# A change to a kernel

A Trainium2 kernel in raw Bass for eight cores. Each change is traced through the code before it is run; then its result is given, and at the end why.

## The inputs

From the reference program:

~~~python
D_MODEL = 1024
BATCH = 1
SEQ = 1024
DEPTH = 1
CHUNK = 64
LEFT_CHUNKS = 8
BAND_CHUNKS = LEFT_CHUNKS + 1
BAND = BAND_CHUNKS * CHUNK
MAX_REL = 128
N_REL = (CHUNK - 1) + MAX_REL + 1
CONV_WIDTH = D_MODEL // 2
CONV_KERNEL = 31
ATT_HEADS = 8
ATT_HEAD_DIM = 64
ATT_WIDTH = ATT_HEADS * ATT_HEAD_DIM
MEM_LEN = 256
MEM_HEADS = 4
MEM_HEAD_DIM = 128
MEM_WIDTH = MEM_HEADS * MEM_HEAD_DIM
N_BRANCHES = 3
D_FF = 2816
EPS = 1e-6
MASK_VALUE = -1e30
COL_CONV = 2 * CONV_WIDTH
COL_ATT = 3 * ATT_WIDTH
COL_MEM = MEM_WIDTH
COL_GATE = N_BRANCHES * D_MODEL
IN_COLS = COL_CONV + COL_ATT + COL_MEM + COL_GATE
kernel_name = "chunk_causal_hybrid_conformer_block"
_drawn_inputs = setup_inputs
def setup_inputs(seed: int = 0) -> dict:
    key = jax.random.key(seed)
    ks = jax.random.split(key, 24)
    L = DEPTH
    def nrm(k, shape, scale):
        return jax.random.normal(k, shape, jnp.float32) * scale
    def gain(k, shape):
        return 1.0 + nrm(k, shape, 0.05)
    return {
        "x": nrm(ks[0], (BATCH, SEQ, D_MODEL), 1.0),
        "mem": nrm(ks[1], (BATCH, MEM_LEN, D_MODEL), 1.0),
        "ffn1_norm": gain(ks[2], (L, D_MODEL)),
        "ffn1_w_up": nrm(ks[3], (L, D_MODEL, 2 * D_FF), D_MODEL ** -0.5),
        "ffn1_w_down": nrm(ks[4], (L, D_FF, D_MODEL), D_FF ** -0.5),
        "mix_norm": gain(ks[5], (L, D_MODEL)),
        "mem_norm": gain(ks[6], (L, D_MODEL)),
        "w_in": nrm(ks[7], (L, D_MODEL, IN_COLS), D_MODEL ** -0.5),
        "b_gate": nrm(ks[8], (L, N_BRANCHES * D_MODEL), 0.1),
        "conv_dw_w": nrm(ks[9], (L, CONV_KERNEL, CONV_WIDTH), CONV_KERNEL ** -0.5),
        "conv_dw_b": nrm(ks[10], (L, CONV_WIDTH), 0.02),
        "conv_ln_g": gain(ks[11], (L, CONV_WIDTH)),
        "conv_ln_b": nrm(ks[12], (L, CONV_WIDTH), 0.02),
        "conv_w_pw": nrm(ks[13], (L, CONV_WIDTH, D_MODEL), CONV_WIDTH ** -0.5),
        "att_rel_bias": nrm(ks[14], (L, ATT_HEADS, N_REL), 0.5),
        "att_w_o": nrm(ks[15], (L, ATT_WIDTH, D_MODEL), ATT_WIDTH ** -0.5),
        "mem_w_kv": nrm(ks[16], (L, D_MODEL, 2 * MEM_WIDTH), D_MODEL ** -0.5),
        "mem_w_o": nrm(ks[17], (L, MEM_WIDTH, D_MODEL), MEM_WIDTH ** -0.5),
        "w_out": nrm(ks[18], (L, D_MODEL, D_MODEL), D_MODEL ** -0.5),
        "ffn2_norm": gain(ks[19], (L, D_MODEL)),
        "ffn2_w_up": nrm(ks[20], (L, D_MODEL, 2 * D_FF), D_MODEL ** -0.5),
        "ffn2_w_down": nrm(ks[21], (L, D_FF, D_MODEL), D_FF ** -0.5),
        "final_norm": gain(ks[22], (D_MODEL,)),
    }
def setup_inputs(seed=0):
    import zlib
    import numpy as np
    out = dict(_drawn_inputs(seed))
    spreads = {}
    factors = {'mix_norm': 2.825,
     'mem_norm': 8.0,
     'b_gate': 4.669,
     'conv_dw_b': 15.666,
     'conv_ln_g': 10.698,
     'conv_ln_b': 29.339,
     'ffn2_norm': 3.012}
    for name, (base, spread) in spreads.items():
        noise = np.random.default_rng([zlib.crc32(name.encode()), seed]).standard_normal(out[name].shape)
        drawn = base * np.exp(spread * noise) if base else spread * noise
        out[name] = __import__('jax').numpy.asarray(drawn.astype(out[name].dtype))
    for name, factor in factors.items():
        out[name] = (out[name] * factor).astype(out[name].dtype)
    return out
~~~

## The kernel

This version passes the check below. Parts that the changes do not touch are left out, as marked.

~~~python
from contextlib import ExitStack
import concourse.bass as bass
from concourse import mybir
F32 = mybir.dt.float32
F32R = mybir.dt.float32r
ALU = mybir.AluOpType
ACT = mybir.ActivationFunctionType
AX = mybir.AxisListType
CORES = 8
P = 128
SEQ = 1024
OWN = SEQ // CORES
CHUNK = 64
BACK = 8 * CHUNK
LOC = BACK + OWN
HN = LOC // 2
LT = LOC // P
D = 1024
KT = D // P
D_FF = 2816
GROUPS = D_FF // (2 * P)
CONV = 512
CT = CONV // P
# ... lines 24 to 36 left out
BANK = 512
# ... lines 38 to 40 left out
TAP_AT = HALO - (TAPS - 1)
UNIT = 1024
# ... lines 43 to 52 left out
U_OUT = U_MIX + 12
U_FFN2 = U_OUT + 8
UNITS = U_FFN2 + 6 * GROUPS
# ... lines 56 to 61 stand in the diff
PIECE = UNIT // 2
SUMS = 4
WEIGHT_SUMS = (((1, 0), "add", (1, 1)), ((1, 1),), ((0, 0), "add", (0, 1)), ((0, 0),),
               ((0, 0), "add", (1, 1)), ((1, 0), "subtract", (0, 0)), ((0, 1), "subtract", (1, 1)))
ROW_SUMS = (((0, 0),), ((1, 0), "subtract", (0, 0)), ((1, 1),), ((0, 1), "subtract", (1, 1)),
            ((0, 0), "add", (1, 1)), ((0, 1), "add", (0, 0)), ((1, 0), "add", (1, 1)))
# ... lines 68 to 78 left out
for _g in range(1, GROUPS):
    STEPS += [("up", _g, j) for j in range(UPS)] + [("down", _g - 1, d) for d in range(KT)]
STEPS += [("down", GROUPS - 1, d) for d in range(KT)]
ALL_PIECES = [(kind, g, 2 * (i // 4) + h if kind == "down" else i) for kind, g, i in STEPS
              if kind == "up" or i % 4 == 0 for h in range(2 if kind == "down" else 1)]
WARM_UP = 12
# ... lines 85 to 92 stand in the diff
N_PAR = C_LNB + CT
MEM_AT = tuple(range(2, 2 + KT))
MEM_ITEMS = MH // 2
# ... lines 96 to 100 left out
MIX_BANK = (1, 2, 0, 3, 4, 5)
# ... lines 102 to 107 left out
def down_unit(base, g, c):
    return base + (6 * g + 8 + c if g < GROUPS - 1 else 6 * g + 4 + c)
# ... lines 110 to 142 left out
def program(nc, a, y_out):
    bias_rows = nc.dram_tensor("bias_rows", (HEADS, P, LOC), F32, kind="Internal").ap()
    with ExitStack() as ctx:
        def sem(name):
            return ctx.enter_context(nc.semaphore(name))
        at = [(nc.sbuf_base + 31) // 32 * 32]
        def size(shape):
            n = 4
            for s in shape[1:]:
                n *= s
            return (n + 31) // 32 * 32
        def place(name, shape, dt, offset):
            return nc.alloc_sbuf_tensor_at(name, shape, dt, offset=offset)
        def fixed(name, shape, dt=F32):
            o = at[0]
            at[0] += size(shape)
            assert at[0] <= nc.sbuf_usable_end
            return place(name, shape, dt, o)
        def region(n):
            o = at[0]
            at[0] += n
            assert at[0] <= nc.sbuf_usable_end
            here = [o]
            def inside(name, shape, dt=F32):
                t = place(name, shape, dt, here[0])
                here[0] += size(shape)
                assert here[0] <= o + n, name
                return t
            def again():
                here[0] = o
                return inside
            return again
        params = fixed("params", [P, N_PAR])
        ones = fixed("ones", [P, P])
        ident = fixed("ident", [P, P])
        eps = fixed("eps", [P, 1])
# ... lines 179 to 185 stand in the diff
        into = raw_region()
        into("f_raw", [P, F_RAW, UNIT])
        mem_tok = into("mem_tok", [P, MT, D])
        hi_region, lo_region = region(size([P, CUT, UNIT])), region(size([P, CUT, UNIT]))
        w_hi = hi_region()("w_hi", [P, CUT, UNIT], F32R)
        w_lo = lo_region()("w_lo", [P, CUT, UNIT], F32R)
        into = hi_region()
        f_hi, sums_a = into("f_hi", [P, F_CUT, PIECE], F32R), into("sums_a", [P, SUMS // 2, PIECE])
        into = lo_region()
# ... lines 195 to 200 left out
        into = h_region()
        s_hi = into("s_hi", [P, STRASSEN, KT // 2, HN], F32R)
        s_lo = into("s_lo", [P, STRASSEN, KT // 2, HN], F32R)
        into = h_region()
        h_hi, h_lo = into("h_hi", [P, KT, LOC], F32R), into("h_lo", [P, KT, LOC], F32R)
        gates = into("gates", [P, 3 * D])
        x_tok = into("x_tok", [P, D])
        g_ffn2, g_fin = into("g_ffn2", [P, D]), into("g_fin", [P, D])
# ... lines 209 to 215 stand in the diff
        q_tok, mq_tok = into("q_tok", [P, BANK]), into("mq_tok", [P, BANK])
        conv_in = into("conv_in", [P, CT, CROWS])
        qt, mqt = into("qt", [P, PAIRS, P]), into("mqt", [P, MH, P])
        glu_sig = into("glu_sig", [P, 2, CROWS])
        conv = into("conv", [P, CT, P])
        conv_tok = into("conv_tok", [P, CONV])
        om_hi, om_lo = into("om_hi", [P, MH, P], F32R), into("om_lo", [P, MH, P], F32R)
        into = x_region()
        into("before_conv", [P, 4 * BANK + CT * CROWS])
        bias_2 = into("bias_2", [P, LOC])
        into = x_region()
# ... lines 227 to 241 left out
        gained = place("gained", [P, KT, LOC], F32, both_hid_at)
        vals = hid_regions[0]()("vals", [P, LT, BANK])
        keys = hid_regions[1]()("keys", [P, PAIRS, LOC])
        into = hid_regions[1]()
        yt = into("yt", [P, KT // 2, P])
        yt_hi, yt_lo = into("yt_hi", [P, KT // 2, P], F32R), into("yt_lo", [P, KT // 2, P], F32R)
        into = hid_regions[0]()
        y, y_part, h2 = into("y", [P, D]), into("y_part", [P, BANK]), into("h2", [P, D])
        junk = hid_regions[0]()("junk", [P, D])
        act_region = region(4 * size([P, LOC]))
        into = act_region()
        up_gate, up_value = into("up_gate", [P, 2, LOC]), into("up_value", [P, 2, LOC])
        into = act_region()
        sq_sum, std, rstd = into("sq_sum", [P, LOC]), into("std", [P, LOC]), into("rstd", [P, LOC])
        into = act_region()
        squared = [into(f"squared{i}", [P, 2, LOC]) for i in range(2)]
        diagonal = act_region()("diagonal", [P, LOC])
        into = act_region()
        bias, probs = into("bias", [P, 2, LOC]), into("probs", [P, 2, LOC])
        into = act_region()
# ... lines 262 to 264 left out
        into = memt_region()
# ... lines 266 to 268 left out
        into = memt_region()
        pt = [into(f"pt{i}", [P, 2, LOC]) for i in range(2)]
        o_hi, o_lo = into("o_hi", [P, PAIRS, P], F32R), into("o_lo", [P, PAIRS, P], F32R)
        into = memt_region()
        hid2 = into("hid2", [P, 2, 2 * P])
        hid2t_hi = into("hid2t_hi", [P, 2, 2, P], F32R)
        hid2t_lo = into("hid2t_lo", [P, 2, 2, P], F32R)
        out = into("out", [P, D])
        ps = ctx.enter_context(nc.psum_tensor("ps", [P, 8 * BANK], F32))
        ps_banks = ps[:].rearrange("p (b c) -> p b c", b=8)
        def bank(b):
            return ps[:, b * BANK:(b + 1) * BANK]
        def halves(b):
            return ps_banks[:, b:b + 2, 0:HN]
        def split(t):
            return t.rearrange("p (i c) -> p i c", i=2)
# ... lines 285 to 293 stand in the diff
        gate_scaled, value_scaled = sem("gate_scaled"), sem("value_scaled")
        row_sum_done, s_hi_done, s_lo_done = sem("row_sum_done"), sem("s_hi_done"), sem("s_lo_done")
        mem_loaded, gates_loaded, mask_loaded, gains_loaded = (
            sem("mem_loaded"), sem("gates_loaded"), sem("mask_loaded"), sem("gains_loaded"))
        bias_loaded = [sem(f"bias_loaded{i}") for i in range(BIASES)]
        rows_stored, y_stored = sem("rows_stored"), sem("y_stored")
        sq_done, sum_done, total_done, std_done = sem("sq_done"), sem("sum_done"), sem("total_done"), sem("std_done")
        row_rcp_done, spread_done, rstd_spread = sem("row_rcp_done"), sem("spread_done"), sem("rstd_spread")
        rstd_done, scaled_done, h_hi_done, h_lo_done = (
            sem("rstd_done"), sem("scaled_done"), sem("h_hi_done"), sem("h_lo_done"))
        first_done, add_done = sem("first_done"), sem("add_done")
        silu_done, prod_done, hid_hi_done, hid_lo_done = (
            sem("silu_done"), sem("prod_done"), sem("hid_hi_done"), sem("hid_lo_done"))
        hid_lo_first = sem("hid_lo_first")
        down_done, acc_done = sem("down_done"), sem("acc_done")
        mem_sq_done, mem_std_done, mem_rstd_done, mem_scaled = (
            sem("mem_sq_done"), sem("mem_std_done"), sem("mem_rstd_done"), sem("mem_scaled"))
        mem_hi_done, mem_lo_done = sem("mem_hi_done"), sem("mem_lo_done")
        mk_out, mv_out, k_out, v_out = sem("mk_out"), sem("mv_out"), sem("k_out"), sem("v_out")
        x_turned, x_tok_done = sem("x_turned"), sem("x_tok_done")
        glu_sig_done, conv_in_done, tap_done, conv_turned = (
            sem("glu_sig_done"), sem("conv_in_done"), sem("tap_done"), sem("conv_turned"))
        ln_sum_done, ln_mean_done, ln_sq_done, ln_std_done = (
            sem("ln_sum_done"), sem("ln_mean_done"), sem("ln_sq_done"), sem("ln_std_done"))
        ln_rstd_done, ln_done, ln_turned, ct_done = (
            sem("ln_rstd_done"), sem("ln_done"), sem("ln_turned"), sem("ct_done"))
        ct_hi_done, ct_lo_done = sem("ct_hi_done"), sem("ct_lo_done")
        q_out, q_turned, qt_out = sem("q_out"), sem("q_turned"), sem("qt_out")
        bias_masked, qk_done, max_done, exp_done = sem("bias_masked"), sem("qk_done"), sem("max_done"), sem("exp_done")
        rcp_done, norm_done, p_turned, pt_out = sem("rcp_done"), sem("norm_done"), sem("p_turned"), sem("pt_out")
        pv_done, o_hi_done, o_lo_done = sem("pv_done"), sem("o_hi_done"), sem("o_lo_done")
        logits_done, sig_done, y_part_done, y_done = (
            sem("logits_done"), sem("sig_done"), sem("y_part_done"), sem("y_done"))
        y_turned, yt_done, yt_hi_done, yt_lo_done = (
            sem("y_turned"), sem("yt_done"), sem("yt_hi_done"), sem("yt_lo_done"))
        res_done, res_sq_done, res_sum_done, res_std_done, res_rstd_done = (
            sem("res_done"), sem("res_sq_done"), sem("res_sum_done"), sem("res_std_done"), sem("res_rstd_done"))
        h2_done, h2_turned, h2t_hi_done, h2t_lo_done = (
            sem("h2_done"), sem("h2_turned"), sem("h2t_hi_done"), sem("h2t_lo_done"))
# ... lines 333 to 340 stand in the diff
            i = raw_slot(u)[0]
            return in_two(w_raw[:, i, :]) if i < RAW else w_wide[:, 2 * (i - RAW):2 * (i - RAW) + 2, 0:PIECE]
        def lo_wait(engine, u):
# ... lines 344 to 391 left out
            ops.tensor_tensor(hid_lo[g % 2][:, t, :], hidden(g, t), hid_hi[g % 2][:, t, :].bitcast(F32),
                              ALU.subtract).then_inc(done, 1)
        block = ctx.enter_context(nc.Block())
# ... lines 395 to 401 stand in the diff
                elif kind == "up":
                    part, tile = i % 2, 1 - i // 2
                    sp.wait_ge(f_sum_done, sum_index(g, UPS - 2 + part) + 1)
                    sp.wait_ge(f_lo_done, piece_up(g, 2 * (3 if tile else 2) + part) + 1)
                else:
                    sp.wait_ge(f_lo_done, piece_down(g, i, 1) + 1)
            f_units = {}
# ... lines 409 to 419 stand in the diff
                if f >= F_RAW:
                    unit_used(*f_units[f - F_RAW])
                sp.dma_start(w_raw[:, f % F_RAW, :], a["weights"][f]).then_inc(w_loaded[f % F_RAW], 16)
            for u in range(UNITS):
                if U_WIDE <= u < U_MIX + 2 * RAW:
                    sp.wait_ge(w_used, U_GATE + (u - U_WIDE) * 3 // 4)
                slot, before = raw_slot(u)
                if before is not None and is_cut(before):
                    lo_wait(sp, before)
                elif before is not None:
                    sp.wait_ge(w_used, before + 1)
                elif slot < F_RAW:
                    unit_used(*f_units[F_UNITS - F_RAW + slot])
                elif slot < RAW:
# ... lines 434 to 440 stand in the diff
            nc.gpsimd.memset(eps[:], EPS).then_inc(const_ready, 1)
            nc.gpsimd.memset(ones[:], 1.0).then_inc(const_ready, 1)
# ... lines 443 to 446 left out
            hidden_at = {piece_up(g + 1, 1): g for g in range(1, GROUPS - 1)}
# ... lines 448 to 457 left out
        def _(pe):
            def step(dst, stationary, moving, start, stop):
                (sh, sl), (mh, ml) = stationary, moving
                nc.tensor.matmul(dst, sh, mh, start=start, stop=False)
                nc.tensor.matmul(dst, sh, ml, start=False, stop=False)
                return nc.tensor.matmul(dst, sl, mh, start=False, stop=stop)
            def both(hi, lo, *at):
                return hi[at], lo[at]
            ALL = slice(None)
            def weight(u, at_col, width):
                s = (ALL, u % CUT, slice(at_col, at_col + width))
                return both(w_hi, w_lo, *s)
# ... lines 470 to 479 left out
            def spread_factors():
                pe.wait_ge(spread_done, 1)
                for r in range(LT):
                    to = 6 * BANK + r * P
# ... lines 484 to 491 left out
            def up_direct(n):
# ... lines 493 to 497 left out
                for k in range(KT):
                    if (n, k) == (4, 2):
                        row_totals()
                    elif (n, k) == (5, 2):
                        spread_factors()
                    mm = nc.tensor.matmul(bank(n)[:, 0:HN], w_raw[:, s, k * P:(k + 1) * P],
                                          gained[:, k, half * HN:(half + 1) * HN], start=k == 0, stop=k == KT - 1)
# ... lines 505 to 512 stand in the diff
                        mm = nc.tensor.matmul(bank(2 * s + half)[:, 0:HN], w_raw[:, s, k * P:(k + 1) * P],
                                              gained[:, k, half * HN:(half + 1) * HN], start=k == 0, stop=k == KT - 1)
                    return mm
                for k in range(KT):
                    pe.wait_ge(gained_done[k // (KT // 2)], k % (KT // 2) + 1)
                    mm = meet(0, k)
                    if k == KT - 1:
                        mm.then_inc(direct_done, 2)
# ... lines 521 to 524 left out
                mm.then_inc(direct_done, 2)
            def up(g, j):
# ... lines 527 to 529 left out
                elif j < 4 and g == 1:
                    pe.wait_ge(direct_out, j + 1)
# ... lines 532 to 723 left out
            def turn_probs(n):
# ... lines 725 to 729 left out
                for i in range(2 * MT if n < MEM_ITEMS else LT):
                    to = 5 * BANK + i * P
                    mm = nc.tensor.transpose(ps[:, to:to + P], probs[:, n % 2, i * P:(i + 1) * P], ident[:])
                mm.then_inc(p_turned, 1)
            def values(n):
                m, _ = probs_of(n)
                at_col = m % 2 * 2 * P
# ... lines 737 to 807 left out
            for n, (c, j) in enumerate(OUT_ORDER):
# ... lines 809 to 827 left out
                mm.then_inc(w_used, 1)
            def up2(g, js):
                for j in js:
# ... lines 831 to 840 left out
                    mm.then_inc(w_used, 1)
# ... lines 842 to 849 left out
            def down2(g):
                pe.wait_ge(hid2t_lo_done, g + 1)
                for c in range(2):
                    if g == GROUPS - 2 and c == 1:
# ... lines 854 to 859 stand in the diff
                    mm.then_inc(w_used, 1)
            up2(0, range(2))
            turn_res(1)
            up2(1, range(2))
            up2(0, range(2, 4))
            for g in range(GROUPS):
                if 0 < g < GROUPS - 1:
                    up2(g + 1, range(2))
                elif g == 0:
# ... lines 869 to 874 left out
        def _(act):
            cut_to = [0]
            def split_hi(n):
                for u in filter(is_cut, range(cut_to[0], min(n, UNITS))):
                    act.wait_ge(w_loaded[raw_slot(u)[0]], 16 * raw_count(u))
                    if u >= CUT:
                        act.wait_ge(w_used, cut_before(u) + 1)
# ... lines 882 to 885 left out
            def after(u):
                split_hi(u + CUT)
                act.wait_ge(w_used, u + 1)
            def copy(dst, src, done, scale=1.0):
                nc.scalar.activation(dst, src, ACT.Copy, scale=scale).then_inc(done, 1)
            def first_squares(i):
                for k in (2 * i, 2 * i + 1):
                    act.wait_ge(x_loaded[k], 16)
                if i >= 2:
                    act.wait_ge(squared_added, i - 1)
                nc.scalar.activation(squared[min(i, 1)][:], x[:, 2 * i:2 * i + 2, :],
                                     ACT.Square).then_inc(squared_done, 1)
            def squares(k):
                if k >= 4:
                    act.wait_ge(sum_done, max(k - 4, 1))
                nc.scalar.activation(sq[:, k % 4, :], x[:, k, :], ACT.Square).then_inc(sq_done, 1)
            def row_deviation():
                act.wait_ge(total_done, 1)
                totals = bank(7)[:, 0:LT * TOTAL_COLS].rearrange("p (r c) -> p r c", r=LT)
                nc.scalar.activation(rowcol[:, 0, :], totals[:, :, 0], ACT.Sqrt, bias=eps[:],
                                     scale=1.0 / D).then_inc(std_done, 1)
            def deviation():
                act.wait_ge(total_done, 2)
                nc.scalar.activation(split(std[:]), halves(0), ACT.Sqrt, bias=eps[:],
                                     scale=1.0 / D).then_inc(std_done, 1)
            def round_rows(i):
                half, k = 1 - i // KT, i % KT
                act.wait_ge(scaled_done, i + 1)
# ... lines 914 to 921 stand in the diff
            def round_pieces(n):
                for p in range(pieces_cut[0], min(n, len(ALL_PIECES))):
                    src, q, f = whole_piece(p)
# ... lines 925 to 932 left out
            def begin_results(g, j):
# ... lines 934 to 936 left out
                for tile, half, sign in FIRST[j // 2]:
                    e = nc.scalar.activation(result(j % 2, tile, half), bank(j % 4)[:, 0:HN], ACT.Copy,
                                             scale=sign)
# ... lines 940 to 948 left out
                rows_rounded[0] += count
            first_squares(0)
# ... lines 951 to 957 stand in the diff
            load_table(ACT.Silu)
            round_rows_1(2)
            act.wait_ge(rstd_spread, 1)
            copy(rstd1[:], ps[:, 6 * BANK:6 * BANK + LOC], rstd_done)
            round_pieces(4)
            round_rows_1(2)
            def memory_squares():
                act.wait_ge(mem_loaded, 16)
                for m in range(MT):
                    e = nc.scalar.activation(mem_sq[:, m, :], mem_tok[:, m, :], ACT.Square,
                                             accum_out=mcol[:, 0, m:m + 1])
                e.then_inc(mem_sq_done, 1)
                act.wait_ge(mem_sq_done, 1)
                nc.scalar.activation(mcol[:, 1, :], mcol[:, 0, :], ACT.Sqrt, bias=eps[:],
                                     scale=1.0 / D).then_inc(mem_std_done, 1)
            def round_memory(k):
                act.wait_ge(acc_done, KT * MEM_AT[k] + 5 + 1)
                nc.scalar.activation(mem_hi[:, k, :].rearrange("p (m c) -> p m c", m=MT),
                                     ps_banks[:, 6:6 + MT, HN:HN + P], ACT.Identity,
                                     scale=params[:, C_MEM + k:C_MEM + k + 1]).then_inc(mem_hi_done, 1)
            def gate_silu(g, t):
                if g == 0:
                    act.wait_ge(direct_out, DIRECT.index((2 * (1 - t), 1)) + 1)
# ... lines 981 to 1077 left out
            nc.scalar.activation(ct[:].rearrange("p t c -> p (t c)"), bank(1), ACT.Square, bias=lcol[:, 1:2],
                                 accum_out=lcol[:, 2:3]).then_inc(ln_sq_done, 1)
            act.wait_ge(ln_sq_done, 1)
            nc.scalar.activation(lcol[:, 3:4], lcol[:, 2:3], ACT.Sqrt, bias=eps[:],
                                 scale=1.0 / CONV).then_inc(ln_std_done, 1)
# ... lines 1083 to 1085 left out
            for t in range(CT):
                nc.scalar.activation(ct[:, t, :], bank(2)[:, t * P:(t + 1) * P], ACT.Silu,
                                     scale=params[:, C_LNG + t:C_LNG + t + 1],
                                     bias=params[:, C_LNB + t:C_LNB + t + 1]).then_inc(ct_done, 1)
            act.wait_ge(ct_done, CT)
            copy(ct_hi[:], ct[:], ct_hi_done)
            def exps(n):
                c = 2 * (n % 2)
                act.wait_ge(max_done, n + 1)
                if n < MEM_ITEMS:
                    for e in range(2):
                        i = nc.scalar.activation(probs[:, n % 2, e * MEM:(e + 1) * MEM],
                                                 bank(3)[:, e * MEM:(e + 1) * MEM], ACT.Exp,
                                                 bias=stat[:, 0, c + e:c + e + 1],
                                                 accum_out=stat[:, 1, c + e:c + e + 1])
                    i.then_inc(exp_done, 1)
                else:
                    nc.scalar.activation(probs[:, n % 2, :], probs[:, n % 2, :], ACT.Exp, scale=-1.0,
                                         bias=stat[:, 0, c:c + 1], accum_out=stat[:, 1, c:c + 1]).then_inc(exp_done, 1)
# ... lines 1105 to 1160 left out
            def own_square(n, c):
                act.wait_ge(res_done, 2 * n + c + 1)
                s = slice(c * BANK, (c + 1) * BANK)
                nc.scalar.activation(junk[:, s], x_tok[:, s], ACT.Square,
                                     accum_out=xcol[:, n, c:c + 1]).then_inc(res_sq_done, 1)
            def own_deviation(n):
                act.wait_ge(res_sum_done, n + 1)
                act.wait_ge(res_sq_done, 2 * n + 2)
                nc.scalar.activation(xcol[:, n, 3:4], xcol[:, n, 1:2], ACT.Sqrt, bias=xcol[:, n, 2:3],
                                     scale=1.0 / D).then_inc(res_std_done, 1)
# ... lines 1171 to 1184 left out
            def round_hidden(g):
                act.wait_ge(hid2_turned, g + 1)
                if g >= 2:
                    act.wait_ge(w_used, down_unit(U_FFN2, g - 2, 1) + 1)
                copy(hid2t_hi[:, g % 2, :, :].rearrange("p i c -> p (i c)"), bank(6 + g % 2)[:, 0:2 * P],
                     hid2t_hi_done)
            for g in range(GROUPS):
# ... lines 1192 to 1194 left out
                if g == 0:
                    split_hi(U_FFN2 + 8)
                    act.wait_ge(w_used, up2_unit(g, 3) + 1)
# ... lines 1198 to 1203 left out
                nc.scalar.activation(silu2[:, g % 2, :], bank(2 + g % 2)[:, 0:2 * P], ACT.Silu,
                                     scale=xcol[:, 0, 4:5]).then_inc(silu2_done, 1)
            split_hi(UNITS - 1)
# ... lines 1207 to 1218 stand in the diff
        @block.vector
        def _(dve):
            cut_to = [0]
            def split_lo(n):
                for u in range(cut_to[0], min(n, UNITS)):
# ... lines 1224 to 1228 left out
            def add_squares(k):
# ... lines 1230 to 1234 left out
                nc.vector.tensor_tensor(sq_sum[:], sq[:, 0, :] if k == 1 else sq_sum[:], sq[:, k % 4, :],
                                        ALU.add).then_inc(sum_done, 1)
            def normalise():
                for half in (1, 0):
                    s = slice(half * HN, (half + 1) * HN)
                    if half == 1:
                        dve.wait_ge(params_loaded, 16)
# ... lines 1242 to 1285 left out
            def add_results(g, j):
                m, part = j // 2, j % 2
                dve.wait_ge(f_used, piece_up(g, j) + 1)
                for e, block_at in enumerate(ADDED[m]):
# ... lines 1290 to 1296 left out
                    nc.vector.tensor_tensor(c, c, bank(j % 4)[:, 0:HN],
                                            ALU.subtract if m in SUBTRACTED else ALU.add).then_inc(add_done, 1)
            def scale_result(g, part, t):
                dve.wait_ge(add_done, add_index(g, 2 * (6 - t) + part + 1, 0))
                c = results[part][:, t, :]
                nc.vector.tensor_tensor(c, c, rstd1[:], ALU.mult).then_inc((gate_scaled, value_scaled)[part], 1)
            def hidden_product(g, t):
                n = 2 * g + (1 - t) + 1
                dve.wait_ge(silu_done, n)
                if g == 0:
                    dve.wait_ge(direct_out, DIRECT.index((2 * (1 - t) + 1, 1)) + 1)
# ... lines 1308 to 1314 left out
                nc.vector.tensor_tensor(hidden(g, t), up_value[:, t, :], up_gate[:, t, :],
                                        ALU.mult).then_inc(prod_done, 1)
            rows_cut = [0]
            def own_row_lo(count):
                for m, chunk in ROWS_AT[rows_cut[0]:rows_cut[0] + count]:
                    rows_cut[0] += 1
                    dve.wait_ge(s_hi_done, rows_cut[0])
                    s = slice(2 * chunk, 2 * chunk + 2)
# ... lines 1323 to 1329 stand in the diff
                dve.wait_ge(squared_done, i + 1)
                if i >= 2:
                    dve.wait_ge(squared_added, i - 1)
                nc.vector.tensor_tensor(to[:], to[:], other[:], ALU.add).then_inc(squared_added, 1)
            def end_first_squares():
                dve.wait_ge(squared_added, KT // 2 - 1)
                nc.vector.tensor_tensor(rstd1[:], squared[0][:, 0, :], squared[0][:, 1, :],
                                        ALU.add).then_inc(squared_added, 1)
            def take_direct(n):
                s, half = DIRECT[n]
                dve.wait_ge(direct_done, n + 1)
                nc.vector.tensor_tensor(result(s % 2, 1 - s // 2, half), bank(n)[:, 0:HN],
                                        rstd1[:, half * HN:(half + 1) * HN], ALU.mult).then_inc(direct_out, 1)
# ... lines 1343 to 1350 left out
            def scale_memory():
# ... lines 1352 to 1354 left out
                for m in range(MT):
                    nc.vector.tensor_scalar(mem_tok[:, m, :], mem_tok[:, m, :], mcol[:, 2, m:m + 1], None,
                                            ALU.mult).then_inc(mem_scaled, 1)
            def cut_memory(k):
                dve.wait_ge(mem_hi_done, k + 1)
                nc.vector.scalar_tensor_tensor(
                    out=mem_lo[:, k, :].rearrange("p (m c) -> p m c", m=MT), in0=ps_banks[:, 6:6 + MT, HN:HN + P],
                    scalar=params[:, C_MEM + k:C_MEM + k + 1],
                    in1=mem_hi[:, k, :].bitcast(F32).rearrange("p (m c) -> p m c", m=MT),
                    op0=ALU.mult, op1=ALU.subtract).then_inc(mem_lo_done, 1)
            def add_down(g, d):
                down_wait(dve, g, d)
                if g > 0:
# ... lines 1368 to 1374 stand in the diff
            own_row_lo(1)
            gain_rows(2)
            own_row_lo(1)
# ... lines 1378 to 1446 left out
            def taps(count, tiles):
                while count and any(len(n) < TAPS for n in taps_of[:tiles]):
                    for t in range(tiles):
# ... lines 1450 to 1452 left out
                        src, dst = conv_in[:, t, TAP_AT + tap:TAP_AT + tap + P], conv[:, t, :]
# ... lines 1454 to 1567 left out
            def mix(i):
                s = slice(MIX[i][1] * BANK, (MIX[i][1] + 1) * BANK)
                sig, src = gates[:, gate_cols(i)], bank(MIX_BANK[i])
# ... lines 1571 to 1610 left out
            def own_partial(n):
                dve.wait_ge(res_sq_done, 2 * n + 1)
                nc.vector.tensor_scalar(xcol[:, n, 2:3], xcol[:, n, 0:1], 1.0 / D, EPS, ALU.mult,
                                        ALU.add).then_inc(res_sum_done, 1)
# ... lines 1615 to 1628 left out
            for g in range(GROUPS):
# ... lines 1630 to 1632 left out
                split_lo(up2_unit(g, 3) + CUT if g > 0 else U_FFN2 + 8)
# ... lines 1634 to 1636 left out
                nc.vector.scalar_tensor_tensor(out=hid2[:, g % 2, :], in0=bank(2 + g % 2)[:, 2 * P:4 * P],
                                               scalar=xcol[:, 0, 4:5], in1=silu2[:, g % 2, :], op0=ALU.mult,
                                               op1=ALU.mult).then_inc(prod2_done, 1)
# ... lines 1640 to 1656 stand in the diff
        w = np.asarray(w)
        r, c = w.shape
        b = w.reshape(r // rows, rows // P, P, c // width, width)
        return b.transpose(0, 3, 2, 1, 4).reshape(r // rows, c // width, P, rows // P * width)
    def stationary(w):
        return list(cut(w, D, P)[0])
# ... lines 1663 to 1698 left out
    assert len(units) == F_UNITS + UNITS
    return np.stack(units)
def kernel(**inputs):
    import numpy as np
    import concourse.bacc as bacc
    from concourse.bass_utils import run_bass_kernel_spmd
    inputs = {k: np.asarray(v) for k, v in inputs.items()}
# ... lines 1706 to 1712 stand in the diff
    rel_ext = np.concatenate([np.repeat(rel[:, -1:], LOC - MAX_REL, axis=1), rel[:, -2::-1],
                              np.repeat(rel[:, :1], EXT - LOC + MAX_REL - (REL - 1), axis=1)], axis=1)
    shared = {
        "mem_in": np.ascontiguousarray(inputs["mem"][0].reshape(MT, P, D).transpose(1, 0, 2)),
        "weights": stream(inputs),
        "params": np.ascontiguousarray(params),
        "rel_ext": np.ascontiguousarray(rel_ext),
        "b_gate": inputs["b_gate"],
        "ffn2_norm": inputs["ffn2_norm"],
        "final_norm": inputs["final_norm"].reshape(1, D),
    }
    x_all = np.concatenate([np.zeros((BACK, D), inputs["x"].dtype), inputs["x"][0]], axis=0)
    query, key = np.arange(OWN)[:, None], np.arange(LOC)[None, :]
    band = (key >= query // CHUNK * CHUNK) & (key < query // CHUNK * CHUNK + BACK + CHUNK)
    in_maps = []
    for core in range(CORES):
# ... lines 1729 to 1735 stand in the diff
    nc = bacc.Bacc("TRN2", target_bir_lowering=False, num_devices=CORES)
    whole = ("rel_ext", "b_gate", "ffn2_norm", "final_norm")
    args = {}
# ... lines 1739 to 1741 left out
    y = nc.dram_tensor("y_out", (OWN, D), F32, kind="ExternalOutput").ap()
# ... lines 1743 to 1745 left out
~~~

## The check

Each version is built for the chip and then run in the instruction-level simulator with its race detector on. The run must end, and the outputs must be finite and agree with the reference within bounds. A version can fail by a data race, a semaphore race, a deadlock, NaN or inf, wrong values, a read of memory that it has not written, or a refusal by the build. The simulator fills memory that was never written with NaN and refuses most reads of bytes that still belong to an earlier tile.

## Change 1, to the kernel above

~~~diff
--- before.py
+++ after.py
@@ -56,6 +56,8 @@
 RAW = 8
 CUT = 4
 TOTAL_COLS = 4
+LAST = BANK // 2
+ON_DVE = 640
 U_WIDE = U_GATE + RAW
 F_RAW = 6
 F_CUT = 6
@@ -85,8 +87,8 @@
 SUM_AHEAD = 4
 ROWS_AT = ((0, 0), (5, 0), (0, 1), (5, 1), (2, 0), (2, 1), (1, 0), (1, 1), (3, 0), (3, 1), (4, 0), (4, 1), (6, 0), (6, 1))
 TWO_ROWS = [m for m, chunk in ROWS_AT if len(ROW_SUMS[m]) > 1 and chunk == 0]
-C_FFN1, C_MIX, C_MEM = 0, KT, 2 * KT
-C_DW = 3 * KT
+C_MIX, C_MEM = 0, KT
+C_DW = 2 * KT
 C_DWB = C_DW + CT * TAPS
 C_LNG = C_DWB + CT
 C_LNB = C_LNG + CT
@@ -179,7 +181,7 @@
         stat = fixed("stat", [P, 3, 4])
         mcol = fixed("mcol", [P, 3, MT])
         lcol = fixed("lcol", [P, 5])
-        xcol = fixed("xcol", [P, 2, 5])
+        xcol = fixed("xcol", [P, 2, 7])
         rowcol = fixed("rowcol", [P, 2, LT])
         raw_region = region(size([P, RAW, UNIT]))
         w_raw = raw_region()("w_raw", [P, RAW, UNIT])
@@ -209,7 +211,9 @@
         mk = into("mk", [P, MH, MEM])
         mv = (into("mv_0", [P, BANK]), mv_1)
         w_wide = h_region()("w_wide", [P, 2 * KT, LOC])
+        gain = fixed("gain", [P, KT])
         x_region = region(size([P, KT, LOC]))
+        first_tile = place("first_tile", [P, KT + LOC], F32, at[0] - size([P, KT, LOC]) - size([P, KT]))
         into = x_region()
         x = into("x", [P, KT, LOC])
         into = x_region()
@@ -285,9 +289,9 @@
         w_loaded = [sem(f"w_loaded{i}") for i in range(2 * RAW)]
         w_hi_done, w_lo_pool, w_lo_dve, w_used = sem("w_hi_done"), sem("w_lo_pool"), sem("w_lo_dve"), sem("w_used")
         const_ready, ident_ready, params_loaded = sem("const_ready"), sem("ident_ready"), sem("params_loaded")
-        gain_loaded, direct_done, direct_out = sem("gain_loaded"), sem("direct_done"), sem("direct_out")
+        direct_done, direct_out = sem("direct_done"), sem("direct_out")
         x_loaded = [sem(f"x_loaded{k}") for k in range(KT)]
-        first_loaded = [sem("first_loaded0"), sem("first_loaded1")]
+        first_loaded = [[sem(f"first_loaded{s}{i}") for i in range(2)] for s in range(2)]
         f_sum_done, f_hi_done, f_lo_done, f_used = sem("f_sum_done"), sem("f_hi_done"), sem("f_lo_done"), sem("f_used")
         gained_done = [sem("gained_done0"), sem("gained_done1")]
         squared_done, squared_added = sem("squared_done"), sem("squared_added")
@@ -333,8 +337,10 @@
         silu2_done, prod2_done, hid2_turned, hid2t_hi_done, hid2t_lo_done = (
             sem("silu2_done"), sem("prod2_done"), sem("hid2_turned"), sem("hid2t_hi_done"), sem("hid2t_lo_done"))
         gained_out, out_done, out_done_act = sem("gained_out"), sem("out_done"), sem("out_done_act")
+        last_half = sem("last_half")
         def bias_of(h):
             return bias_2[:] if h % BIASES == 2 else bias[:, h % BIASES, :]
+        LAST_PIECES = ((slice(0, BANK), 0), (slice(BANK, BANK + LAST), 1), (slice(BANK + LAST, D), 5))
         def in_two(t):
             return t.rearrange("p (i c) -> p i c", i=2)
         def raw(u):
@@ -395,7 +401,10 @@
         @block.sync
         def _(sp):
             def load_rows(k):
-                sp.dma_start(x[:, k, :], a["x_in"][k]).then_inc(x_loaded[k], 16)
+                if k == 0:
+                    sp.dma_start(first_tile[:], a["first_in"]).then_inc(x_loaded[0], 16)
+                else:
+                    sp.dma_start(x[:, k, :], a["x_in"][k - 1]).then_inc(x_loaded[k], 16)
             def unit_used(kind, g, i):
                 if kind == "up" and g == 0:
                     sp.wait_ge(direct_done, DIRECT.index((i, 1)) + 1)
@@ -409,11 +418,17 @@
             for g in range(GROUPS):
                 f_units.update({up_unit(0, g, s): ("up", g, s) for s in range(4)})
                 f_units.update({down_unit(0, g, c): ("down", g, c) for c in range(2)})
+            def load_first(s, i):
+                cols = slice(i * PIECE // 2, (i + 1) * PIECE // 2)
+                sp.dma_start(w_raw[:, s, cols], a["weights"][s][:, cols]).then_inc(first_loaded[s][i], 16)
             for k in range(KT):
                 load_rows(k)
                 if k < 2:
-                    sp.dma_start(w_raw[:, k, 0:PIECE], a["weights"][k][:, 0:PIECE]).then_inc(first_loaded[k], 16)
-                elif 3 <= k < 5:
+                    load_first(k, 0)
+                elif k == 2:
+                    load_first(0, 1)
+                    load_first(1, 1)
+                elif k < 5:
                     sp.dma_start(w_raw[:, k - 3, PIECE:UNIT],
                                  a["weights"][k - 3][:, PIECE:UNIT]).then_inc(w_loaded[k - 3], 16)
             for f in range(2, F_UNITS):
@@ -434,7 +449,7 @@
                     sp.wait_ge(mem_lo_done, KT)
                 sp.dma_start(raw(u), in_two(a["weights"][F_UNITS + u])).then_inc(w_loaded[slot], 16)
             sp.wait_ge(out_done, 1)
-            sp.dma_start(y_out[:, 0:BANK], out[:, 0:BANK]).then_inc(y_stored, 16)
+            sp.dma_start(y_out[:, 0:ON_DVE], out[:, 0:ON_DVE]).then_inc(y_stored, 16)
             sp.wait_ge(y_stored, 32)
         @block.gpsimd
         def _(pool):
@@ -505,8 +520,8 @@
                 mm.then_inc(direct_done, 1)
             def up_first():
                 def meet(s, k):
-                    if k == 0:
-                        pe.wait_ge(first_loaded[s], 16)
+                    if k in (0, 2):
+                        pe.wait_ge(first_loaded[s][k // 2], 16)
                     elif k == KT // 2:
                         f_raw_wait(pe, s)
                     for half in range(2):
@@ -854,6 +869,15 @@
                         turn_hidden(g + 1)
                     u = down_unit(U_FFN2, g, c)
                     lo_wait(pe, u)
+                    if u == UNITS - 1:
+                        for to in (0, LAST):
+                            for i in range(2):
+                                mm = step(bank(c)[:, to:to + LAST], both(hid2t_hi, hid2t_lo, ALL, g % 2, i),
+                                          weight(u, i * BANK + to, LAST), False, i == 1)
+                            if to == 0:
+                                mm.then_inc(last_half, 1)
+                        mm.then_inc(w_used, 1)
+                        continue
                     for i in range(2):
                         mm = step(bank(c), both(hid2t_hi, hid2t_lo, ALL, g % 2, i), weight(u, i * BANK, BANK),
                                   g == 0 and i == 0, g == GROUPS - 1 and i == 1)
@@ -914,8 +938,6 @@
                 copy(h_hi[:, k, half * HN:(half + 1) * HN], scaled[half][:, k, :], h_hi_done)
             def load_table(function):
                 nc.scalar.activation(spare[:], eps[:], function)
-            gain = slice(C_FFN1, C_FFN1 + KT)
-            act.dma_start(params[:, gain], a["params"][:, gain]).then_inc(gain_loaded, 16)
             act.wait_ge(const_ready, 3)
             load_table(ACT.Sqrt)
             pieces_cut = [0]
@@ -951,7 +973,7 @@
             round_rows_1(4)
             first_squares(1)
             first_squares(2)
-            act.dma_start(params[:, KT:N_PAR], a["params"][:, KT:N_PAR]).then_inc(params_loaded, 16)
+            act.dma_start(params[:], a["params"]).then_inc(params_loaded, 16)
             first_squares(3)
             round_rows_1(4)
             row_deviation()
@@ -1207,12 +1229,17 @@
             round_hidden(GROUPS - 1)
             split_hi(UNITS)
             load_table(ACT.Sqrt)
-            for c in range(2):
-                own_square(1, c)
-            own_deviation(1)
-            act.wait_ge(gained_out, 2)
+            for i, (s, at_col) in enumerate(LAST_PIECES):
+                act.wait_ge(res_done, 2 + i + 1)
+                nc.scalar.activation(junk[:, s], x_tok[:, s], ACT.Square,
+                                     accum_out=xcol[:, 1, at_col:at_col + 1]).then_inc(res_sq_done, 1)
+            act.wait_ge(res_sum_done, 3)
+            act.wait_ge(res_sq_done, 2 + len(LAST_PIECES))
+            nc.scalar.activation(xcol[:, 1, 3:4], xcol[:, 1, 5:6], ACT.Sqrt, bias=xcol[:, 1, 6:7],
+                                 scale=1.0 / D).then_inc(res_std_done, 1)
+            act.wait_ge(gained_out, len(LAST_PIECES))
             act.wait_ge(res_rstd_done, 2)
-            s = slice(BANK, 2 * BANK)
+            s = slice(ON_DVE, D)
             copy(out[:, s], out[:, s], out_done_act, scale=xcol[:, 1, 4:5])
             act.wait_ge(out_done_act, 1)
             act.dma_start(y_out[:, s], out[:, s]).then_inc(y_stored, 16)
@@ -1323,7 +1350,7 @@
                     cut(s_lo[:, m, s, :], whole_rows(m, chunk), s_hi[:, m, s, :], s_lo_done)
             def gain_rows(k):
                 dve.wait_ge(x_loaded[k], 16)
-                nc.vector.tensor_scalar(gained[:, k, :], x[:, k, :], params[:, C_FFN1 + k:C_FFN1 + k + 1], None,
+                nc.vector.tensor_scalar(gained[:, k, :], x[:, k, :], gain[:, k:k + 1], None,
                                         ALU.mult).then_inc(gained_done[k // (KT // 2)], 1)
             def add_first_squares(i):
                 to, other = squared
@@ -1368,7 +1395,6 @@
                     dve.wait_ge(acc_done, KT * (g - 1) + d + 1)
                 nc.vector.scalar_tensor_tensor(out=split(x[:, d, :]), in0=halves(2 * ((d + 2) % 4)), scalar=0.5,
                                                in1=split(x[:, d, :]), op0=ALU.mult, op1=ALU.add).then_inc(acc_done, 1)
-            dve.wait_ge(gain_loaded, 16)
             gain_rows(0)
             gain_rows(1)
             sum_rows(5, range(1))
@@ -1640,17 +1666,25 @@
             split_lo(UNITS - 1)
             cut_hidden(GROUPS - 1)
             split_lo(UNITS)
-            for c in range(2):
-                s = slice(c * BANK, (c + 1) * BANK)
-                dve.wait_ge(w_used, down_unit(U_FFN2, GROUPS - 1, c) + 1)
-                nc.vector.scalar_tensor_tensor(out=x_tok[:, s], in0=bank(c), scalar=0.5, in1=x_tok[:, s], op0=ALU.mult,
+            for i, (s, at_col) in enumerate(LAST_PIECES):
+                if i == 1:
+                    dve.wait_ge(last_half, 1)
+                else:
+                    dve.wait_ge(w_used, UNITS - 1 + i // 2)
+                nc.vector.scalar_tensor_tensor(out=x_tok[:, s], in0=ps[:, s], scalar=0.5, in1=x_tok[:, s], op0=ALU.mult,
                                                op1=ALU.add).then_inc(res_done, 1)
-                dve.wait_ge(res_done, 2 + c + 1)
+                dve.wait_ge(res_done, 2 + i + 1)
                 nc.vector.tensor_tensor(out[:, s], x_tok[:, s], g_fin[:, s], ALU.mult).then_inc(gained_out, 1)
-                if c == 0:
+                if i == 0:
                     own_partial(1)
+                elif i == 1:
+                    dve.wait_ge(res_sum_done, 2)
+                    dve.wait_ge(res_sq_done, 4)
+                    nc.vector.scalar_tensor_tensor(out=xcol[:, 1, 6:7], in0=xcol[:, 1, 1:2], scalar=1.0 / D,
+                                                   in1=xcol[:, 1, 2:3], op0=ALU.mult, op1=ALU.add).then_inc(res_sum_done, 1)
             own_factor(1)
-            nc.vector.tensor_scalar(out[:, 0:BANK], out[:, 0:BANK], xcol[:, 1, 4:5], None, ALU.mult).then_inc(out_done, 1)
+            nc.vector.tensor_scalar(out[:, 0:ON_DVE], out[:, 0:ON_DVE], xcol[:, 1, 4:5], None,
+                                    ALU.mult).then_inc(out_done, 1)
 def stream(inputs):
     import numpy as np
     def cut(w, rows, width):
@@ -1706,7 +1740,7 @@
     def columns(v):
         return v.reshape(-1, P).T
     params = np.concatenate(
-        [columns(inputs[n].reshape(-1)) for n in ("ffn1_norm", "mix_norm", "mem_norm")]
+        [columns(inputs[n].reshape(-1)) for n in ("mix_norm", "mem_norm")]
         + [inputs["conv_dw_w"][0].reshape(TAPS, CT, P).transpose(2, 1, 0).reshape(P, CT * TAPS)]
         + [columns(inputs[n][0]) for n in ("conv_dw_b", "conv_ln_g", "conv_ln_b")], axis=1)
     rel = inputs["att_rel_bias"][0]
@@ -1729,7 +1763,8 @@
         local = x_all[core * OWN:core * OWN + LOC]
         seen = band & (key + core * OWN >= BACK)
         in_maps.append({
-            "x_in": np.ascontiguousarray(local.T).reshape(KT, P, LOC),
+            "first_in": np.concatenate([columns(inputs["ffn1_norm"].reshape(-1)), local.T[0:P]], axis=1),
+            "x_in": np.ascontiguousarray(local.T[P:]).reshape(KT - 1, P, LOC),
             "mask": np.where(seen, np.float32(0), np.float32(NEG)).astype(np.float32),
             **shared,
         })
~~~

### Trace

1. Diff, in order.
 - `LAST = 256`, `ON_DVE = 640`; `C_FFN1` goes and the params columns shift down by 8.
 - `xcol` goes from 5 to 7 columns.
 - New `gain` [P, 8], with `first_tile` laid over `gain` and x tile 0.
 - Semaphores: `gain_loaded` removed, `first_loaded` becomes 2x2, `last_half` added.
 - SP loads `first_in` in place of x tile 0, and the first weight halves go in quarters.
 - y store split at column 640.
 - PE: `meet` waits at k = 0 and 2; the last down unit runs in two column halves of bank 1.
 - ACT: one params DMA; three final squares; a new deviation; scales 640:1024.
 - DVE: `gain_rows` reads `gain`; three final pieces; scales 0:640.
 - Host: params without ffn1_norm, new `first_in`, and `x_in` with 7 tiles.

2. Placement. `gain` is 8*4 = 32 bytes. `x_region` is 8*640*4 = 20480 bytes. `first_tile` starts at `at[0] - 20480 - 32`, which is the start of `gain`, provided `at[0]` is 32-aligned; it starts aligned and grows by multiples of 32. Its columns 0:8 are `gain` and 8:648 are `x[:, 0, :]`, which is the first tensor of the region. Space: `xcol` is 40 bytes before and 56 after, both padded to 64. Params lose 32 bytes and `gain` adds 32, so the net growth is zero.

3. Host shapes. `columns(ffn1_norm)` is [128, 8] and `local.T[0:P]` is [128, 640], so `first_in` is [128, 648], matching the tile. `x_in` is 896 rows as (7, 128, 640), and `a["x_in"][k - 1]` for k = 1 to 7 uses indices 0 to 6. The declaration of `args` is left out.

4. Is `gain` read before it lands? DVE starts with `gain_rows(0)`, whose `dve.wait_ge(x_loaded[0], 16)` now covers both gain and x tile 0. Later calls wait on another tile, but DVE has already passed that wait. The removed `gain_loaded` wait is thus replaced.

5. Params. The former second DMA carried mix, mem and conv columns under `params_loaded`; the new one carries exactly those. `C_MIX, C_MEM = 0, KT` and `C_DW = 2 * KT` match the new concatenation. `params_loaded` still rises by 16 once, at the same point in ACT's stream.

6. First weights. `load_first(s, 0)` fills columns 0:256 and `load_first(s, 1)` fills 256:512. The DMA order is: x0 with (0,0), x1 with (1,0), x2 with (0,1) and (1,1), then the upper halves at k = 3 and 4 under `w_loaded[0]` and `w_loaded[1]`. `meet(s, k)` reads `k * P:(k + 1) * P`: k = 0 and 1 need quarter 0, k = 2 and 3 need quarter 1, k = 4 takes `f_raw_wait`. Each `first_loaded` semaphore has a single DMA, so no increment can be mistaken for another. The body for s = 1 is partly left out, but `meet` holds its waits itself.

7. Last down unit, indices. `down_unit(U_FFN2, 10, 1)` is U_FFN2 + 60 + 4 + 1 = U_FFN2 + 65 = `UNITS - 1`, so the branch runs for g = 10, c = 1 only. Pass `to = 0` writes ps columns 512:768 from weight columns 0:256 and 512:768. Pass `to = 256` writes ps 768:1024 from weight columns 256:512 and 768:1024. Start is False, correct for the first pass since g = 0 opened the group. The sums are the same products as before, and every column is covered.

8. Final counts. Group n = 0 leaves `res_done` 2, `res_sq_done` 2, `res_sum_done` 1. The pieces then give `res_done` 3, 4, 5, and ACT waits 3, 4, 5. `own_partial(1)` waits `res_sq_done` 3 and makes `res_sum_done` 2. Piece 1 waits for 2 and 4 and makes 3. ACT waits for 3 and 5, then computes sqrt(xcol5/D + xcol6), where xcol6 = xcol1/D + xcol0/D + EPS. That is the full mean square. No deadlock: ACT's third square waits on DVE's third STT, which follows the `xcol[6]` step needing only two squares.

9. Output ranges. DVE scales 0:640 and signals `out_done`; SP stores 0:640. ACT waits `gained_out` 3, scales 640:1024 and stores it. The ranges are disjoint, and 16 + 16 meets `y_stored` 32. The 512:640 columns are written by piece 1's `tensor_tensor` on DVE; DVE later waits `res_done` 5, set by its own later STT. VectorE is strict FIFO, and `own_factor(1)`'s body is left out. Column 5 and 6 operands are SBUF [P, 1], which are legal.

10. Waits before the PSUM reads. Piece 0 waits `w_used` >= UNITS - 1, which is unit UNITS - 2 used, so all writes of bank 0 are done. Piece 2 waits `w_used` >= UNITS, so all of bank 1 is done. Piece 1 is different: `dve.wait_ge(last_half, 1)`, then `in0=ps[:, s]` with s = 512:768, bank 1 columns 0:256.

11. What is PE doing then? `mm.then_inc(last_half, 1)` sits on the sixth matmul of pass `to = 0`. Six more matmuls follow into `bank(c)[:, 256:512]`, also bank 1, on all 128 partitions. Does any line keep them out until DVE has read? PE has no wait between the passes: `lo_wait(pe, u)` precedes both, and none names `res_done`. Does any line hold DVE until they end? The `w_used` = UNITS increment comes after the second pass, and piece 1 does not wait on it. The two accesses are unordered in both directions.

12. Do disjoint columns save it? A bank holds 512 fp32, so 512:768 and 768:1024 share bank 1, in all four quadrants. The Trainium skill's PSUM page says that a TensorE write and a VectorE access in one bank and quadrant collide even at different addresses, and that guards must go by bank and quadrant. The removed code waited for `w_used` of the whole unit before touching `bank(1)`.

13. Can the timing hide it? DVE first does piece 0's STT, its multiply and `own_partial`, so it may arrive after PE has finished. If it arrives earlier, its read can start while the second pass runs. Nothing in the code picks the harmless case, so an ordering check at bank grain sees a conflict. A check by bytes alone would not.

14. Weighing. Placement, counts, values and stores close. The one open place is piece 1's read of bank 1 beside PE's last six matmuls. The values would probably be right in a run without collision, so the forecast failure is the unordered bank access. The remaining doubt is how finely the detector looks at PSUM.

Verdict before the run: it fails with a data race (chance of passing: 36 in 100).

### Result

The version read memory that it had not written, or went out of bounds.

~~~text
RuntimeError: Attempt to read data for sbuf tensor x_84 (id: 41) accessed memory that's potentially conflicting with
  - first_tile_83 (line 157, 
~~~

## Why change 1 failed

Another version passed the same check. Against the failing version (the hunks that bear on the fault; one other is left out):

~~~diff
--- before.py
+++ after.py
@@ -211,11 +211,10 @@
         mk = into("mk", [P, MH, MEM])
         mv = (into("mv_0", [P, BANK]), mv_1)
         w_wide = h_region()("w_wide", [P, 2 * KT, LOC])
-        gain = fixed("gain", [P, KT])
-        x_region = region(size([P, KT, LOC]))
-        first_tile = place("first_tile", [P, KT + LOC], F32, at[0] - size([P, KT, LOC]) - size([P, KT]))
+        x_region = region(size([P, KT]) + size([P, KT, LOC]))
         into = x_region()
-        x = into("x", [P, KT, LOC])
+        x_gain = into("x_gain", [P, KT + KT * LOC])
+        gain, x = x_gain[:, 0:KT], x_gain[:, KT:KT + KT * LOC].rearrange("p (k c) -> p k c", k=KT)
         into = x_region()
         q_tok, mq_tok = into("q_tok", [P, BANK]), into("mq_tok", [P, BANK])
         conv_in = into("conv_in", [P, CT, CROWS])
@@ -340,7 +339,8 @@
         last_half = sem("last_half")
         def bias_of(h):
             return bias_2[:] if h % BIASES == 2 else bias[:, h % BIASES, :]
-        LAST_PIECES = ((slice(0, BANK), 0), (slice(BANK, BANK + LAST), 1), (slice(BANK + LAST, D), 5))
+        LAST_PIECES = ((slice(0, BANK), 0, bank(0)), (slice(BANK, BANK + LAST), 1, bank(1)[:, 0:LAST]),
+                       (slice(BANK + LAST, D), 5, bank(4)[:, 0:LAST]))
         def in_two(t):
             return t.rearrange("p (i c) -> p i c", i=2)
         def raw(u):
@@ -402,7 +402,7 @@
         def _(sp):
             def load_rows(k):
                 if k == 0:
-                    sp.dma_start(first_tile[:], a["first_in"]).then_inc(x_loaded[0], 16)
+                    sp.dma_start(x_gain[:, 0:KT + LOC], a["first_in"]).then_inc(x_loaded[0], 16)
                 else:
                     sp.dma_start(x[:, k, :], a["x_in"][k - 1]).then_inc(x_loaded[k], 16)
             def unit_used(kind, g, i):
@@ -869,18 +869,13 @@
                         turn_hidden(g + 1)
                     u = down_unit(U_FFN2, g, c)
                     lo_wait(pe, u)
-                    if u == UNITS - 1:
-                        for to in (0, LAST):
-                            for i in range(2):
-                                mm = step(bank(c)[:, to:to + LAST], both(hid2t_hi, hid2t_lo, ALL, g % 2, i),
-                                          weight(u, i * BANK + to, LAST), False, i == 1)
-                            if to == 0:
-                                mm.then_inc(last_half, 1)
-                        mm.then_inc(w_used, 1)
-                        continue
-                    for i in range(2):
-                        mm = step(bank(c), both(hid2t_hi, hid2t_lo, ALL, g % 2, i), weight(u, i * BANK, BANK),
-                                  g == 0 and i == 0, g == GROUPS - 1 and i == 1)
+                    for b, cols in ((0, slice(0, BANK)),) if c == 0 else ((1, slice(0, LAST)), (4, slice(LAST, BANK))):
+                        for i in range(2):
+                            mm = step(bank(b)[:, 0:cols.stop - cols.start], both(hid2t_hi, hid2t_lo, ALL, g % 2, i),
+                                      weight(u, i * BANK + cols.start, cols.stop - cols.start),
+                                      g == 0 and i == 0, g == GROUPS - 1 and i == 1)
+                        if (g, b) == (GROUPS - 1, 1):
+                            mm.then_inc(last_half, 1)
                     mm.then_inc(w_used, 1)
             up2(0, range(2))
             turn_res(1)
@@ -1666,12 +1661,12 @@
             split_lo(UNITS - 1)
             cut_hidden(GROUPS - 1)
             split_lo(UNITS)
-            for i, (s, at_col) in enumerate(LAST_PIECES):
+            for i, (s, _, src) in enumerate(LAST_PIECES):
                 if i == 1:
                     dve.wait_ge(last_half, 1)
                 else:
                     dve.wait_ge(w_used, UNITS - 1 + i // 2)
-                nc.vector.scalar_tensor_tensor(out=x_tok[:, s], in0=ps[:, s], scalar=0.5, in1=x_tok[:, s], op0=ALU.mult,
+                nc.vector.scalar_tensor_tensor(out=x_tok[:, s], in0=src, scalar=0.5, in1=x_tok[:, s], op0=ALU.mult,
                                                op1=ALU.add).then_inc(res_done, 1)
                 dve.wait_ge(res_done, 2 + i + 1)
                 nc.vector.tensor_tensor(out[:, s], x_tok[:, s], g_fin[:, s], ALU.mult).then_inc(gained_out, 1)
~~~

The message names the pair: a read through `x` meets bytes held by `first_tile`. `place("first_tile", [P, KT + LOC], F32, ...)` lays a separate tensor over `gain` (bytes 0 to 32 of it) and `x[:, 0, :]` (bytes 32 to 2592). SP's only load of that data is `sp.dma_start(first_tile[:], a["first_in"])`, so the bytes belong to `first_tile`. After `x_loaded[0]` reaches 16, `gain_rows(0)` on DVE reads `x[:, 0, :]` and `gain[:, 0:1]`, and `first_squares(0)` on ACT reads `x[:, 0:2, :]`. Before those reads no printed line writes `x[:, 0, :]` under the name `x` or `gain` under its own name; tile 1 of `x` is loaded under `x`. The refused read is one through `x`, as the message says; the printed part does not say which instruction made it.

The deciding rule is the check's own: most reads of bytes that still belong to an earlier tile are refused. The message confirms it.

The repair allocates one `x_gain`, makes `gain` and `x` views of it, and loads `x_gain[:, 0:KT + LOC]`. Writer and readers then share one tensor. The layout and wait are unchanged in substance, so this satisfies the checker rather than curing a data error. On a chip the addresses coincide and the DMA's full count precedes the read, so this fault alone would not harm a run there.

The trace in hindsight. Step 2 proved only the arithmetic: "Its columns 0:8 are `gain` and 8:648 are `x[:, 0, :]`". Step 4 then closed with "The removed `gain_loaded` wait is thus replaced." Together they took equal addresses plus a semaphore as enough, and never asked under which name the bytes were written. Step 14 repeated the error with "Placement, counts, values and stores close", so its "one open place" was not the only one, and the forecast data race was not the failure reported. The three separate names `gain`, `first_tile` and `x`, with one DMA into `first_tile`, showed it against the stated rule of the check.

Step 9 leaned on "VectorE is strict FIFO" for `out[:, 512:640]`; the skill's VectorE page says the drain between two operations does not make a same-engine read-after-write safe, but also that one intervening VectorE operation removes the stale read. Here the third piece's two operations, and a wait on the first of them, stand between the write and the scaling, so the step's conclusion holds. The passing version keeps that order.

Steps 10 to 13 describe a real unordered sharing of bank 1, a hazard on the chip by the PSUM page, but this run stopped on another fault, so it shows nothing about it. The passing version removes that sharing: the last 256 columns go to `bank(4)`. Whether the detector would have reported it is not shown by either run.

To carry over. When a change loads data through a new tensor placed over existing ones, check for each reader that the bytes were written under the reader's own tensor; matching addresses and a correct semaphore do not satisfy this simulator.
